# A change to a kernel

A Trainium2 kernel in raw Bass. Each change is traced through the code before it is run; then its result is given, and at the end why.

## The inputs

From the reference program:

~~~python
D_MODEL = 1024
BATCH = 1
SEQ = 512
DEPTH = 2
GRID_W = 64
CTX_LEN = 256
N_MIXERS = 3
RW_HEAD = 64
RW_HEADS = D_MODEL // RW_HEAD
RW_DECAY_LORA = 64
RW_AAA_LORA = 64
RW_GATE_LORA = 128
AT_HEAD = 128
AT_Q_HEADS = D_MODEL // AT_HEAD
AT_KV_HEADS = 2
Q_BLOCK = 128
ROPE_BASE = 10000.0
NA_HEAD = 64
NA_HEADS = D_MODEL // NA_HEAD
WIN_H = 8
WIN_W = 16
D_FF = -(-8 * D_MODEL // (3 * 256)) * 256
N_RWKV = len(range(0, DEPTH, N_MIXERS))
N_GQA = len(range(1, DEPTH, N_MIXERS))
N_NA = len(range(2, DEPTH, N_MIXERS))
RMS_EPS = 1e-6
LNX_EPS = 64e-5
NORM_EPS = 1e-12
kernel_name = "hybrid_rwkv7_gqa_natten_prefix_dit"
~~~

## The kernel

This version passes the check below. Parts that the changes do not touch are left out, as marked.

~~~python
import collections
from contextlib import ExitStack
import numpy as np
import concourse.bass as bass
from concourse import mybir
F32 = mybir.dt.float32
F32R = mybir.dt.float32r
ALU = mybir.AluOpType
ACT = mybir.ActivationFunctionType
AX = mybir.AxisListType.X
P = 128
D = 1024
CT = D // P
CTX, LAT = 256, 512
TOK = CTX + LAT
SEGS = ((0, CTX), (CTX, LAT))
HALF_TOK = TOK // 2
PAD = TOK + 1
PAD_BLOCKS = ((0, HALF_TOK + 2), (HALF_TOK + 1, HALF_TOK))
# ... lines 20 to 23 left out
NCH = TOK // CH
# ... lines 25 to 28 left out
PMODB, PC, PGQ, PGK = 0, 96, 112, 113
PMU = 114
# ... lines 31 to 34 left out
PKEEP, PHALF = PC, PC + CT
# ... lines 36 to 39 left out
        self.eng, self.sem, self.off, self.n, self.outer = eng, sem, 0, 0, []
# ... lines 41 to 51 left out
def signal(eng, ins, sem, value):
    ins.then_inc(sem, 1)
    eng.wait_ge(sem, value)
def need(eng, sem, n):
    if not isinstance(n, int) or n > 0:
        eng.wait_ge(sem, n)
# ... lines 58 to 65 left out
class Core:
# ... lines 67 to 69 left out
    def sb(self, name, shape):
        return self.ctx.enter_context(self.nc.sbuf_tensor(name, shape, F32))
    def sem(self, name):
        return self.ctx.enter_context(self.nc.semaphore(name))
# ... lines 74 to 81 left out
MOD_EARLY = 8
MOD_SHARE = 14
MOD_ROWS = 32
MOD_DEEP, MOD_PARTS = 2, 2
class Modulation:
    def __init__(self, c, ctx, d, name, deep, batches, parts, before=None):
# ... lines 88 to 92 left out
        self.loaded, (self.product, self.copied, self.turned, self.stored) = c.mod_loaded, c.mod_sems
# ... lines 94 to 110 left out
    def load(self, sp, n, i):
        piece = self.parts * (n - self.first) + i
        need(sp, self.product, self.done_pieces + piece - self.deep + 1)
        l, at = n // (MOD_BLOCKS // 2), n % (MOD_BLOCKS // 2) * MOD_W
        sp.dma_start(self.raw[piece % self.deep][:], self.src[l][:, self.tiles * i:self.tiles * (i + 1), at:at + MOD_W])\
            .then_inc(self.loaded[piece % self.deep], 16)
    def multiply(self, pe, n):
# ... lines 118 to 121 left out
        at = 2 * (MOD_SHARE - 1 - slot)
        for i in range(self.parts):
# ... lines 124 to 126 left out
            for j in range(self.tiles):
                k = self.tiles * i + j
                column = 32 * (k % 4)
# ... lines 130 to 140 left out
    def copy(self, act, batch):
        act.wait_ge(self.product, self.done_pieces + self.parts * (sum(self.batches[batch]) - self.first))
        need(act, self.turned, self.done_batches + batch)
        self.nc.scalar.copy(self.row[:], self.bank(batch)[:, 0:MOD_W]).then_inc(self.copied, 1)
    def store(self, dve, batch):
# ... lines 146 to 149 left out
        mod = by_block(c.mod[:].rearrange("p l m r -> p (l m) r")[:, 2 * first:2 * (first + count), :])
        turned = self.bank(batch)[:, MOD_W:MOD_W + 2 * MOD_ROWS].rearrange("p (q n r) -> p n q r", q=2, r=2)[:, 0:count]
        bias = c.par[:, PMODB + 2 * first:PMODB + 2 * (first + count)].unsqueeze(2).to_broadcast([P, 2 * count, 2])
        self.nc.vector.tensor_tensor(mod, turned, by_block(bias), ALU.add).then_inc(self.stored, 1)
    def gain(self, dve, l, kind, base, r):
# ... lines 155 to 161 stand in the diff
    with ExitStack() as ctx:
        sb = lambda n, s: ctx.enter_context(nc.sbuf_tensor(n, s, F32))
        sem = c.passing
# ... lines 165 to 168 left out
        mods = Modulation(c, ctx, d, "mod0", 8, ((0, MOD_EARLY),), 2)
        rows_loaded, first_loaded = [sem(f"par_loaded{n}") for n in range(3)], sem("ident_loaded")
        x_loaded = [sem("ctx_loaded"), sem("x_loaded")]
        rows_turned, rows_copied, consts, gated, less = (sem(n) for n in (
            "par_turned", "par_copied", "constants", "cond_silu", "less_made"))
        squared, rooted, inverted = (sem(n) for n in ("x_squared", "x_rooted", "x_inverted"))
# ... lines 175 to 182 stand in the diff
             row_of(d["c_ctx"]), d["at_gq"], d["at_gk"]],
# ... lines 184 to 187 left out
            + [d[n].rearrange("a (m p) -> (a m) p", p=P) for n in ("rw_lnx_g", "rw_lnx_b")],
# ... lines 189 to 195 stand in the diff
            at = 0
# ... lines 197 to 199 left out
        with nc.Block() as block:
            @block.sync
            def _(sp):
# ... lines 203 to 205 left out
                sp.dma_start(xt[:, 2:T, :], d["x"][0].rearrange("(t p) e -> p t e", p=P)).then_inc(x_loaded[1], 16)
# ... lines 207 to 209 left out
                for n in range(MOD_EARLY):
# ... lines 211 to 219 stand in the diff
            def _(pe):
# ... lines 221 to 249 left out
                turn_rows(1, c.bank[7])
# ... lines 251 to 266 stand in the diff
            def _(dve):
                v = nc.vector
                def copy_rows(n, at, bank, order):
                    dve.wait_ge(rows_turned, order)
                    v.tensor_copy(c.par[:, at:at + sizes[n]], bank[:, 0:sizes[n]]).then_inc(rows_copied, 1)
                v.memset(c.cond[:], 0.0).then_inc(consts, 1)
                v.memset(c.ones[:], 1.0).then_inc(consts, 1)
                v.memset(c.eps[:, 0:1], 1e-6).then_inc(consts, 1)
                v.memset(c.eps[:, 1:2], 64e-5).then_inc(consts, 1)
                for at in (0, CTX + 1, PAD + 1):
                    v.memset(a[:, :, at:at + 1], 0.0).then_inc(consts, 1)
                copy_rows(0, 0, c.bank[0], 1)
                dve.wait_ge(first_loaded, 16)
                v.tensor_reduce(c.fold[:], c.ident[:].rearrange("p (j m) -> p m j", m=MOD_ROWS), AX, ALU.add)\
                    .then_inc(consts, 1)
# ... lines 282 to 294 left out
                v.tensor_scalar(c.par[:, PLESS:PLESS + CT], c.par[:, PKA:PKA + CT], -1.0, 1.0, ALU.mult, ALU.add).then_inc(less, 1)
                dve.wait_ge(gated, 1)
# ... lines 297 to 328 stand in the diff
                act.wait_ge(rows_copied, 1)
                nc.scalar.activation(c.cond[:, :, 2 * MOD_SHARE - 2:2 * MOD_SHARE].rearrange("p k r -> p r k"),
                                     c.par[:, PC:PC + 16].rearrange("p (r k) -> p r k", k=CT), ACT.Silu).then_inc(gated, 1)
# ... lines 332 to 335 left out
                act.wait_ge(squared, T)
                nc.scalar.activation(std[:], squares[:], ACT.Sqrt, scale=1.0 / D, bias=c.eps[:, 0:1]).then_inc(rooted, 1)
# ... lines 338 to 352 stand in the diff
    LATENT, CONTEXT = 4, 5
# ... lines 354 to 378 left out
    def sums(self, pe):
# ... lines 380 to 406 left out
    def scale(self, dve, k):
# ... lines 408 to 410 left out
        for at, n in self.segs:
# ... lines 412 to 415 left out
    def shift(self, k, at):
        return self.c.mod[:, self.layer, 24 * self.kind + k, (1 if at == 0 else 0):(2 if at == 0 else 1)]
    def high(self, act, k):
        for q, (at, n) in enumerate(self.segs):
# ... lines 420 to 423 left out
        for q, (at, n) in enumerate(self.segs):
# ... lines 425 to 431 left out
        self.at, self.width, self.segs, self.sums, self.spread = at, width, segs, sums, spread
        self.cols = slice(at, at + width)
        self.blocks = range(at // P, (at + width) // P)
class HalvedNorm:
    def __init__(self, c, ctx, name, h, layer, kind, hi, lo, halves, plain=None):
        sem = lambda n: ctx.enter_context(c.nc.semaphore(f"{name}_{n}"))
# ... lines 438 to 444 left out
        self.normed, self.rounded, self.plain_made, self.rest = (each(n) for n in ("normed", "rounded", "plain", "rest"))
# ... lines 446 to 464 left out
    def sums(self, pe, b):
# ... lines 466 to 493 left out
    def scale(self, dve, k, b):
# ... lines 495 to 502 left out
        for at, n, r in side.segs:
# ... lines 504 to 507 left out
    def shift(self, k, r):
        return self.c.mod[:, self.layer, 24 * self.kind + k, r:r + 1]
    def high(self, act, k, b):
        act.wait_ge(self.normed[b], k + 1)
        for at, n, r in self.halves[b].segs:
# ... lines 513 to 520 left out
        for at, n, r in self.halves[b].segs:
# ... lines 522 to 556 left out
class SplitWeights:
# ... lines 558 to 561 left out
        self.loaded, (self.rounded, self.rest, self.product) = c.weight_sems[0:2], c.weight_sems[2:5]
        self.at, self.loads = c.weight_units, c.weight_loads
        c.weight_units, c.weight_loads = c.weight_units + units, [c.weight_loads[s] + loads[s] for s in range(2)]
    def free(self, sp, n):
        need(sp, self.rest, self.at + n - 1)
    def load(self, sp, n, s, src):
        self.free(sp, n)
        sp.dma_start(self.raw[s][:, 0:src.shape[1], :], src).then_inc(self.loaded[s], 16)
# ... lines 570 to 574 left out
    def subtract(self, eng, n, s, k_tiles):
        eng.wait_ge(self.rounded, self.at + n + 1)
        signal(eng, eng.tensor_tensor(self.lo[s][:, 0:k_tiles, :], self.raw[s][:, 0:k_tiles, :],
                                                 self.hi[s][:, 0:k_tiles, :].bitcast(F32), ALU.subtract), self.rest,
               self.at + n + 1)
# ... lines 580 to 587 left out
        mm = pe.matmul(out, a, b, start=(first and n == 0), stop=(last and n == 2), skip_group_check=onto)
    return mm
def rwkv_inputs(c, d, a, xx, pre, mix_lo0, w_raw, hidden, full, dram, mods_before):
    nc = c.nc
    with ExitStack() as ctx:
        sb = lambda n, s, dt=F32: ctx.enter_context(nc.sbuf_tensor(n, s, dt))
        done_before, sem = c.leave(), c.passing
        UNITS = 3 * CT
        HALF_K = CT // 2
# ... lines 597 to 605 stand in the diff
        mods = Modulation(c, ctx, d, "mod1", MOD_DEEP, batches, MOD_PARTS, mods_before)
        gains = sem("norm_gains")
# ... lines 608 to 612 left out
        shifted, mixed, mix_rounded, mix_rest = (sem(n) for n in ("shifted", "mixed", "mix_rounded", "mix_rest"))
# ... lines 614 to 618 left out
        evac_lat, evac_ctx, kept = sem("proj_lat_copied"), sem("proj_ctx_copied"), sem("rkv_stored")
# ... lines 620 to 632 left out
        def mods_of(n):
            count, steps = MOD_BLOCKS - MOD_EARLY, CT * (UNITS - 1)
            places = [(2 * b + 1) * steps // (2 * count) for b in range(count)]
            return [(MOD_EARLY + b, at % CT) for b, at in enumerate(places) if at // CT == n]
        def mixed_large(q, k):
# ... lines 638 to 651 stand in the diff
                def load_low(m):
                    need(sp, low_rest, CT * m)
# ... lines 654 to 657 left out
                        sp.dma_start(low_raw[:], small[m]).then_inc(low_loaded, 16)
                def load_mods(n):
# ... lines 660 to 666 stand in the diff
                    m, i = n // CT, n % CT
                    load(2 * n + 3)
# ... lines 669 to 672 left out
                    if n == UNITS - 1:
                        sp.wait_ge(mix_rest, UNITS)
                        sp.wait_ge(low_mix_rest, UNITS)
                        sp.wait_ge(kept, 16 * 2 * CT)
# ... lines 677 to 682 left out
                    sp.dma_start(dram[m][:, i, :], out(n)).then_inc(kept, 16)
                sp.wait_ge(kept, 16 * UNITS)
            @block.tensor
            def _(pe):
# ... lines 687 to 697 left out
                def mod(b):
# ... lines 699 to 713 stand in the diff
                                              (w_hi[part % 3][:, j, :], w_lo[part % 3][:, j, :]),
                                              (mix_hi[m % 2][:, k, at:at + width], mix_lo[m % 2][:, k, at:at + width]),
                                              k == 0, k == CT - 1)
                        if j == HALF_K - 1:
                            mm.then_inc(w_product, 1)
# ... lines 719 to 726 left out
            def _(dve):
# ... lines 728 to 738 stand in the diff
                    v.tensor_scalar(x[:, 0:CTX:CTX - 1], x[:, 0:CTX:CTX - 1], of[:, k, 1:2], None, ALU.add)
                    return v.tensor_scalar(x[:, CTX + 1:PAD:LAT - 1], x[:, CTX + 1:PAD:LAT - 1], of[:, k, 0:1], None, ALU.add)
                def fill(k):
                    for r, cols in SIDES:
                        ins = v.tensor_scalar(pre[:, k, cols], pre[:, k, cols], c.gain[:, 0, 0, r, k:k + 1],
                                              c.mod[:, 0, k, r:r + 1], ALU.mult, ALU.add)
                    signal(dve, ins, filled, k // 2 + 1)
                def first_edges(k):
                    if k % 2:
                        dve.wait_ge(filled_odd, k // 2 + 1)
                    at_edges(pre[:, k, :], first_edge, k).then_inc(mixed, 1)
# ... lines 750 to 752 left out
                def mix(out_, mu, k, done):
                    signal(dve, v.scalar_tensor_tensor(out_, xx[:, k, :], c.par[:, PMU + 8 * mu + k:PMU + 8 * mu + k + 1],
                                                       a[:, k, 1:PAD + 1], ALU.mult, ALU.add), mixed, done)
# ... lines 756 to 763 stand in the diff
                def rest_low(n, nth, step):
# ... lines 765 to 771 left out
                    signal(dve, v.tensor_tensor(low_mix_lo[:], full[1][:], low_mix_hi[:].bitcast(F32), ALU.subtract),
                           low_mix_rest, step + 1)
# ... lines 774 to 797 stand in the diff
                    if n < CT:
                        shift(n + 1)
# ... lines 800 to 807 left out
                    if m < 2 and not low_steps(n):
                        rest_large(m + 1, i)
                    for b, _ in mods_of(n):
# ... lines 811 to 817 stand in the diff
                dve.wait_ge(mods.stored, mods.done_batches + len(batches))
                for l in range(2):
                    for kind, base in ((0, PNM), (1, PNF)):
                        for r in range(2):
                            if l or kind:
                                mods.gain(v, l, kind, base, r).then_inc(gains, 1)
            @block.gpsimd
            def _(pool):
                nc.clear_and_free_semaphores(done_before)
            @block.scalar
# ... lines 828 to 840 stand in the diff
                    m, k = step // CT, step % CT
# ... lines 842 to 844 left out
                    act.wait_ge(mixed, mixed_low(n, nth) + 1)
                    need(act, low_product, step)
                    signal(act, nc.scalar.copy(low_mix_hi[:], full[1][:]), mix_rounded, mixed_low(n, nth) + 1)
                def fill(k):
                    for r, cols in SIDES:
                        ins = nc.scalar.activation(pre[:, k, cols], pre[:, k, cols], ACT.Identity, scale=c.gain[:, 0, 0, r, k:k + 1],
                                                   bias=c.mod[:, 0, k, r:r + 1])
                    ins.then_inc(filled_odd, 1)
# ... lines 853 to 859 stand in the diff
                        ins = nc.scalar.activation(a[:, k, cols], a[:, k, cols], ACT.Identity, scale=c.gain[:, 0, 0, r, k:k + 1],
                                                   bias=c.mod[:, 0, k, r:r + 1])
                    ins.then_inc(modulated, 1)
                def finish_low(m):
                    act.wait_ge(low_product, CT * (m + 1))
                    if m == 2:
                        act.wait_ge(kept, 16 * (UNITS - 2))
                    f = (ACT.Tanh, ACT.Copy, ACT.Sigmoid)[m]
                    for b, src, dst, width in PAD_PIECES:
# ... lines 869 to 883 stand in the diff
                    m, i = n // CT, n % CT
                    round_weights(2 * n + 2)
# ... lines 886 to 891 left out
                    for b, _ in mods_of(n):
# ... lines 893 to 899 stand in the diff
                    signal(act, ins, evac_ctx, n + 1)
                    if n in (CT, 2 * CT, UNITS - 1):
# ... lines 902 to 923 left out
def recurrence(c, d, dram, hidden, full):
    nc = c.nc
    with ExitStack() as ctx:
        sb = lambda n, s: ctx.enter_context(nc.sbuf_tensor(n, s, F32))
        done_before, sem = c.leave(), c.passing
# ... lines 929 to 945 left out
        keep = sb("keep", [P, TOK])
# ... lines 947 to 955 left out
        state, kept = [sb(f"state{q}", [P, 2, CH]) for q in range(2)], sb("state_kept", [P, 2, CH])
# ... lines 957 to 973 left out
        before = lambda e: ep[0][:, :, 0:CH] if e == 0 else ep[1][:, :, 1:]
        through = lambda e: ep[0][:, :, 1:] if e == 0 else ep[1][:, :, 0:CH]
# ... lines 976 to 1389 left out
        with nc.Block() as block:
            @block.sync
            def _(sp):
# ... lines 1393 to 1395 left out
                def load(t):
# ... lines 1397 to 1992 left out
        sem = lambda n: ctx.enter_context(c.nc.semaphore(f"{name}_{n}"))
# ... lines 1994 to 1998 left out
        self.rounded, self.rest, self.product = sem("weights_rounded"), sem("weights_rest"), sem("product")
# ... lines 2000 to 2004 left out
        self.w_hi, self.w_lo = ([sb(f"{n}{s}", F32R) for s in range(4)] for n in ("hi", "lo"))
# ... lines 2006 to 2078 left out
        bank, side = (2 * (m % 2) + b if m < 4 else 4 * b + m - 4), self.norm.halves[b]
        for at, n, r in side.segs:
# ... lines 2081 to 2085 left out
        def subtract(n):
            dve.wait_ge(self.rounded, n + 1)
            self.nc.vector.tensor_tensor(self.w_lo[n % 4][:], self.raw[n % 2][:], self.w_hi[n % 4][:].bitcast(F32), ALU.subtract)\
                .then_inc(self.rest, 1)
# ... lines 2090 to 2114 left out
            def _(sp):
                def pair(i):
                    for s in range(2):
                        cols = slice(s * P, s * P + P) if isinstance(i, int) else bass.ds((2 * i + s) * P, P)
                        if not isinstance(i, int):
                            w.load(sp, 2 * i + s, s, view[:, :, cols])
                by_two(sp, 0, CT // 2, pair)
            @block.tensor
            def _(pe):
                def pair(i):
                    for s in range(2):
                        n = 2 * i + s
                        pe.wait_ge(w.rest, w.at + n + 1)
                        need(pe, added, ns * (n - 1))
                        for k in range(CT):
                            for q, (at, width) in enumerate(blocks):
                                mm = three_passes(pe, c.bank[2 * s + q][:, 0:width], (w.hi[s][:, k, :], w.lo[s][:, k, :]),
                                                  (hi[:, k, at:at + width], lo[:, k, at:at + width]),
                                                  k == 0, k == CT - 1)
                        mm.then_inc(w.product, 1)
                by_two(pe, 0, CT // 2, pair)
            @block.scalar
            def _(act):
                def pair(i):
                    for s in range(2):
                        w.round(act, 2 * i + s, s, i, CT)
                        if not isinstance(i, int):
                            act.wait_ge(added, ns * (2 * i + s - 1))
                            norm.square(act, 2 * i + s - 2, s)
                by_two(act, 0, CT // 2, pair)
                norm.table(act)
            @block.gpsimd
            def _(pool):
                norm.clear(pool)
                with pool.Fori(1, CT // 2) as i:
                    for s in range(2):
                        norm.accumulate(pool, 2 * i + s - 2, s)
# ... lines 2152 to 2169 left out
def feed_forward(c, d, h, hi, lo, layer, segs, norm, following=None):
# ... lines 2171 to 2175 left out
    UP, UNITS = 2 * HT, 2 * HT + CT
# ... lines 2177 to 2179 left out
        sem = lambda n: ctx.enter_context(nc.semaphore(f"{name}_{n}"))
# ... lines 2181 to 2198 left out
            def _(sp):
                def tile(half, m, parity):
                    col = (half * HT + m) * P
                    cols = slice(col, col + P) if isinstance(m, int) else bass.ds(col, P)
                    for s in range(2):
                        w.load(sp, UNITS * half + 2 * m + s, s, up[s][:, :, cols])
                def outputs(half, j):
                    for s in range(2):
                        col = (2 * j + s) * P
                        cols = slice(col, col + P) if isinstance(j, int) else bass.ds(col, P)
                        w.load(sp, UNITS * half + UP + 2 * j + s, s, down[:, half * HT:(half + 1) * HT, cols])
                halves(sp, tile, outputs)
# ... lines 2211 to 2293 left out
            def _(pool):
                for s in range(2):
                    w.subtract(pool, s, s, CT)
                if following:
                    pool.wait_ge(norm.summed, norm.number + 1)
                    following.clear(pool)
                    with pool.Fori(1, CT // 2) as j:
                        for s in range(2):
                            following.accumulate(pool, 2 * j + s - 2, s)
            @block.vector
            def _(dve):
                def multiply(half, m, parity):
                    t = HT * half + m
                    dve.wait_ge(w.product, w.at + UNITS * half + 2 * m + 2)
                    dve.wait_ge(activated, t + 1)
                    for q, (at, width) in enumerate(blocks):
                        g = slice(at - at0, at - at0 + width)
                        ins = nc.vector.tensor_tensor(prod[:, g], c.bank[4 * parity + 2 + q][:, 0:width], silu[:, g], ALU.mult)
                    signal(dve, ins, multiplied, t + 1)
                    dve.wait_ge(g_rounded, t + 1)
                    at = bass.ds(m, 1) if not isinstance(m, int) else slice(m, m + 1)
                    flat = lambda g: g[:, at, :].rearrange("p o t -> p (o t)")
                    signal(dve, nc.vector.tensor_tensor(flat(g_lo), prod[:], flat(g_hi).bitcast(F32), ALU.subtract),
                           g_rest, t + 1)
# ... lines 2318 to 2353 left out
SLOTS = 4
PAIRS = FT // 2
HALF_K = CT // 2
# ... lines 2357 to 2366 left out
        self.total, self.at = {}, {}
# ... lines 2368 to 2374 left out
def feed_forward_seven(c, ctx, place, d, h, hi, lo, norm, before, following):
# ... lines 2376 to 2399 left out
    sem = lambda n: ctx.enter_context(nc.semaphore(f"ffn0_{n}"))
    sb = lambda n, s, dt=F32: place.enter_context(nc.sbuf_tensor(f"ffn0_{n}", s, dt))
    raw = [sb(f"raw{s}", [P, CT * 2 * P]) for s in range(2)]
    w_hi = [sb(f"w_hi{s}", [P, HALF_K, P], F32R) for s in range(SLOTS)]
# ... lines 2404 to 2406 left out
    with nc.sbuf_tensor("ffn0_operand", [P, CT, TOK], F32) as y:
# ... lines 2408 to 2414 left out
    sums = sb("sums", [P, 4, HALF_K, P])
# ... lines 2416 to 2419 left out
    summed, rounded, rest, product = (sem(n) for n in ("weight_sums", "weight_rounded", "weight_rest", "products"))
# ... lines 2421 to 2446 left out
        row, at = {"B11": (0, 0), "B12": (0, H), "B21": (1, 0), "B22": (1, H),
                   "T1": (0, 0), "T3": (0, H), "T4": (1, 0), "T2": (1, H)}[name]
# ... lines 2449 to 2556 left out
        part = PARTS - 1
# ... lines 2558 to 2583 left out
    class Part:
# ... lines 2585 to 2591 left out
        load = sum = round = low = normalize = plain_first = plain = silu = multiply = nothing
# ... lines 2593 to 2597 left out
    def sync(sp):
        class Sp(Part):
            def load(self, item):
# ... lines 2601 to 2617 left out
    def tensor(pe):
        class Pe(Part):
# ... lines 2620 to 2629 left out
                self.freed[self.use.at[("bank",) + key]] = (sem_of, n)
# ... lines 2631 to 2660 left out
            def multiply(self, unit, q):
                if unit == 1:
                    self.frees((1, q), dve_done, self.of("dve", 1, q))
                elif q == 0:
                    self.frees((unit, "P1"), dve_done, self.of("dve", unit, 0))
# ... lines 2666 to 2778 left out
    def vector(dve):
        v = nc.vector
        class Dve(Part):
# ... lines 2782 to 2822 left out
            def multiply(self, unit, q):
# ... lines 2824 to 2883 left out
    sem = lambda n: ctx.enter_context(nc.semaphore(n))
# ... lines 2885 to 2986 left out
        for part in (first, second):
# ... lines 2988 to 3015 left out
        for n, part in enumerate((first, second)):
# ... lines 3017 to 3060 left out
def attend(c, q, k, v, o_hi, o_lo, following, raw):
    nc = c.nc
    QT = LAT // P
    T = TOK // P
# ... lines 3065 to 3068 left out
    with ExitStack() as ctx:
        sb = lambda n, s: ctx.enter_context(nc.sbuf_tensor(n, s, F32))
        sem = lambda n: ctx.enter_context(nc.semaphore(n))
# ... lines 3072 to 3081 left out
        with nc.Block() as block:
            @block.sync
            def _(sp):
                for s in range(2):
                    sp.dma_start(raw[s][:], following[:, :, s * P:(s + 1) * P]).then_inc(c.weight_sems[s], 16)
# ... lines 3087 to 3133 left out
                def copy(n):
                    h, at = n // QT, n % QT * P
                    act.wait_ge(turned, n + 1)
                    need(act, out_ready, h - 1)
                    signal(act, nc.scalar.copy(pt[h % 2][:, :, at:at + P].rearrange("p (b s) t -> p b s t", b=2),
                                               c.banks[:, 4:6, 0:HALF].rearrange("p b (s t) -> p b s t", t=P)), copied, n + 1)
# ... lines 3140 to 3153 left out
            def _(dve):
# ... lines 3155 to 3161 left out
                def scale(n):
# ... lines 3163 to 3179 left out
def store(c, h, out):
    nc = c.nc
    T = LAT // P
    with ExitStack() as ctx:
# ... lines 3184 to 3186 left out
        with nc.Block() as block:
            @block.tensor
            def _(pe):
                for t in range(T):
                    for q in range(2):
                        n = 2 * t + q
                        if n >= 4:
                            pe.wait_ge(copied, n - 3)
                        for k in range(4):
                            mm = pe.transpose(c.bank[n % 4][:, k * P:(k + 1) * P],
                                              h[:, 4 * q + k, CTX + t * P:CTX + (t + 1) * P], c.ident[:])
                        mm.then_inc(turned, 1)
            @block.vector
            def _(dve):
                for n in range(2 * T):
                    dve.wait_ge(turned, n + 1)
                    nc.vector.tensor_copy(y[:, n // 2, 512 * (n % 2):512 * (n % 2) + 512], c.bank[n % 4][:])\
                        .then_inc(copied, 1)
            @block.sync
            def _(sp):
                for t in range(T):
                    sp.wait_ge(copied, 2 * t + 2)
                    sp.dma_start(rows[t], y[:, t, :]).then_inc(stored, 16)
                sp.wait_ge(stored, 16 * T)
def backbone(nc, d, out):
    with ExitStack() as ctx:
        c = Core(nc, ctx)
        c.banks = ctx.enter_context(nc.psum_tensor("banks", [P, 8, 512], F32))
        c.bank = [c.banks[:, n, :] for n in range(8)]
# ... lines 3216 to 3218 left out
        c.par, c.mod, c.gain = c.sb("par", [P, NPAR]), c.sb("mod", [P, 2, 48, 2]), c.sb("gain", [P, 2, 2, 2, CT])
        c.cond, c.eps = c.sb("cond", [P, CT, 2 * MOD_SHARE - 2 + MOD_ROWS]), c.sb("eps", [P, 2])
# ... lines 3221 to 3226 stand in the diff
        c.norms, c.norm_steps = 0, 0
        c.norm_sems = [c.sem(f"norm_{n}") for n in (
            "squared", "pooled", "summed", "rooted", "inverted", "spread", "normed", "rounded", "rest")]
        c.weight_sems = [c.sem(f"weights_{n}") for n in ("loaded0", "loaded1", "rounded", "rest", "product")]
        c.weight_units, c.weight_loads = 0, [0, 0]
        wide = lambda n, dt=F32: nc.sbuf_tensor(n, [P, CT, TOK], dt)
        with nc.sbuf_tensor("hidden", [P, 3, TOK], F32) as hidden, nc.sbuf_tensor("mix_full0", [P, PAD], F32) as full0, \
                nc.sbuf_tensor("mix_full1", [P, PAD], F32) as full1:
            full = (full0, full1)
            with nc.sbuf_tensor("shifted", [P, CT, PAD], F32) as xx, nc.sbuf_tensor("normed", [P, CT, PAD + 2], F32) as a, \
                    ExitStack() as ctx:
                with nc.sbuf_tensor("mix_unshifted", [P, CT, PAD], F32) as pre:
                    pass
                mix_lo0 = ctx.enter_context(nc.sbuf_tensor("mix_lo0", [P, CT, PAD], F32R))
                proj_raw = [ctx.enter_context(nc.sbuf_tensor(f"proj_raw{s}", [P, CT // 2, P], F32)) for s in range(3)]
                mods = opening(c, d, a, xx, pre, proj_raw, spill)
# ... lines 3243 to 3246 left out
        with wide("operand_hi", F32R) as hi, wide("operand_lo", F32R) as lo, ExitStack() as ctx:
# ... lines 3248 to 3256 left out
            with nc.sbuf_tensor("q_heads", [P, HEADS, LAT], F32) as q, nc.sbuf_tensor("k_heads", [P, KV_HEADS, TOK], F32) as k, \
                    nc.sbuf_tensor("v_rows", [P, TOK // P, KV_HEADS * P], F32) as v:
# ... lines 3259 to 3262 left out
                        def _(sp):
                            out_proj.sync(sp)
                            ffn.sync(sp)
                            proj.sync(sp, ffn.up_done)
                        @block.tensor
                        def _(pe):
                            out_proj.tensor(pe)
                            ffn.tensor(pe)
                            proj.tensor(pe)
                        @block.scalar
                        def _(act):
                            first_round, ffn_scalar = ffn.scalar(act, proj.first_round)
                            out_proj.scalar(act, first_round)
                            ffn_scalar()
                            proj.scalar(act)
                        @block.gpsimd
                        def _(pool):
                            nc.clear_and_free_semaphores(c.leave())
                            out_proj.gpsimd(pool, ffn.first_low)
                            ffn.gpsimd(pool, proj.first_low)
                            proj.gpsimd(pool)
                        @block.vector
                        def _(dve):
                            out_proj.vector(dve)
                            last_add = ffn.vector(dve)
                            proj.vector(dve, last_add)
# ... lines 3289 to 3297 left out
def shape_tables():
# ... lines 3299 to 3308 left out
    keep = np.broadcast_to(np.arange(TOK) % CH != 0, (P, TOK)).astype(f)
# ... lines 3310 to 3338 left out
~~~

## The check

Each version is built for the chip and then run in the instruction-level simulator with its race detector on. The run must end, and the outputs must be finite and agree with the reference within bounds. A version can fail by a data race, a semaphore race, a deadlock, NaN or inf, wrong values, a read of memory that it has not written, or a refusal by the build. The simulator fills memory that was never written with NaN and refuses most reads of bytes that still belong to an earlier tile.

## Change 1, to the kernel above

~~~diff
--- before.py
+++ after.py
@@ -155,7 +155,6 @@
         c = self.c
         return dve.scalar_tensor_tensor(c.gain[:, l, kind, r, :], c.mod[:, l, 24 * kind + 8:24 * kind + 16, r], 1.0,
                                         c.par[:, base + 8 * l:base + 8 * l + 8], ALU.add, ALU.mult)
-KEPT = 4
 def opening(c, d, a, xx, pre, first_weights, spilled):
     nc = c.nc
     T = TOK // P
@@ -175,8 +174,7 @@
         scaled = [sem(f"x_was_scaled{n}") for n in range(2)]
         turned, raw_copied = sem("tokens_turned"), sem("x_channels_copied")
         s_turned, xs_copied, gains = sem("xs_turned"), sem("xs_copied"), sem("norm0_gains")
-        first_sum, sums, differed, kept, premixed = (sem(n) for n in (
-            "first_neighbours", "neighbours", "neighbour_difference", "own_part", "mixed_unshifted"))
+        sums, kept, premixed = (sem(n) for n in ("neighbours", "own_part", "mixed_unshifted"))
         row_of = lambda x: x.rearrange("(m p) -> m p", p=P)
         lists = [
             [d["mod_b"].rearrange("l (m p) -> (l m) p", p=P), d["c"].rearrange("b (m p) -> (b m) p", p=P),
@@ -189,7 +187,7 @@
             [d[n].rearrange("a (m p) -> (a m) p", p=P) for n in ("norm_mix", "norm_ffn")],
         ]
         sizes = [114, 120, 32]
-        OWN = (range(0, 3), range(3, T))
+        OWN = (range(0, 4), range(4, T))
         lat_bank = lambda k: c.bank[(4 + k) % 6]
         scaled_bank = lambda k: c.bank[4 - 2 * (k % 3):6 - 2 * (k % 3)]
         def rows_load(eng, n):
@@ -211,9 +209,9 @@
                     for i in range(2):
                         mods.load(sp, n, i)
                 wr = d["rw_wr"][0].rearrange("(k p) e -> p k e", p=P)
-                for part in range(2):
-                    sp.dma_start(first_weights[part][:], wr[:, CT // 2 * part:CT // 2 * (part + 1), 0:P])\
-                        .then_inc(c.weight_sems[part], 16)
+                for part in range(3):
+                    n, k = part // 2, CT // 2 * (part % 2)
+                    sp.dma_start(first_weights[part][:], wr[:, k:k + CT // 2, n * P:n * P + P]).then_inc(c.first_weights[part], 16)
                 sp.wait_ge(raw_copied, 4 + CT)
                 sp.dma_start(spilled, h[:]).then_inc(c.spilled, 16)
             @block.tensor
@@ -251,16 +249,13 @@
                 turn_rows(2, c.bank[6])
                 pe.wait_ge(gated, 1)
                 pe.wait_ge(rows_copied, 3)
-                mods.multiply(pe, 0)
-                mods.multiply(pe, 1)
                 pe.wait_ge(raw_copied, 4 + CT)
                 for n in range(2):
                     pe.wait_ge(scaled[n], len(OWN[n]))
                 for k in range(CT):
                     turn_scaled(k)
-                    if k % 2:
-                        mods.multiply(pe, 2 + k // 2)
-                mods.multiply(pe, 6)
+                    if k:
+                        mods.multiply(pe, k - 1)
                 mods.multiply(pe, 7)
                 mods.turn(pe, 0)
             @block.vector
@@ -297,32 +292,17 @@
                 first = c.par[:, PMU:PMU + CT]
                 v.tensor_scalar(c.par[:, PKEEP:PKEEP + CT], first, -1.0, 1.0, ALU.mult, ALU.add).then_inc(less, 1)
                 signal(dve, v.tensor_scalar(c.par[:, PHALF:PHALF + CT], first, 0.5, None, ALU.mult), less, 3)
+                dve.wait_ge(consts, 8)
                 for k in range(CT):
-                    if k == 0:
-                        dve.wait_ge(consts, 8)
-                        dve.wait_ge(xs_copied, 1)
-                        signal(dve, v.tensor_tensor(xx[:, 0, :], a[:, 0, 0:PAD], a[:, 0, 2:PAD + 2], ALU.add), first_sum, 1)
-                    else:
-                        dve.wait_ge(sums, k)
-                    if k < KEPT:
-                        signal(dve, v.scalar_tensor_tensor(xx[:, k, :], xx[:, k, :], 0.5, a[:, k, 1:PAD + 1], ALU.mult,
-                                                           ALU.subtract), differed, k + 1)
-                        own, factor = a[:, k, 1:PAD + 1], PMU
-                    else:
-                        dve.wait_ge(kept, k - KEPT + 1)
-                        own, factor = pre[:, k, :], PHALF
-                    v.scalar_tensor_tensor(pre[:, k, :], xx[:, k, :], c.par[:, factor + k:factor + k + 1], own,
+                    dve.wait_ge(xs_copied, k + 1)
+                    signal(dve, v.tensor_tensor(xx[:, k, :], a[:, k, 0:PAD], a[:, k, 2:PAD + 2], ALU.add), sums, k + 1)
+                    dve.wait_ge(kept, k + 1)
+                    v.scalar_tensor_tensor(pre[:, k, :], xx[:, k, :], c.par[:, PHALF + k:PHALF + k + 1], pre[:, k, :],
                                            ALU.mult, ALU.add).then_inc(premixed, 1)
                 mods.store(dve, 0)
                 dve.wait_ge(mods.stored, 1)
                 for r in range(2):
                     mods.gain(v, 0, 0, PNM, r).then_inc(gains, 1)
-            @block.gpsimd
-            def _(pool):
-                pool.wait_ge(consts, 8)
-                for k in range(1, CT):
-                    pool.wait_ge(xs_copied, k + 1)
-                    nc.gpsimd.tensor_tensor(xx[:, k, :], a[:, k, 0:PAD], a[:, k, 2:PAD + 2], ALU.add).then_inc(sums, 1)
             @block.scalar
             def _(act):
                 act.wait_ge(consts, 8)
@@ -338,15 +318,19 @@
                 act.wait_ge(inverted, 1)
                 for t in OWN[1]:
                     nc.scalar.activation(xs[:, t, :], xt[:, t, :], ACT.Identity, scale=std[:, t:t + 1]).then_inc(scaled[1], 1)
+                def keep(k):
+                    if k == 0:
+                        act.wait_ge(less, 3)
+                    act.wait_ge(xs_copied, k + 1)
+                    nc.scalar.activation(pre[:, k, :], a[:, k, 1:PAD + 1], ACT.Identity, scale=c.par[:, PKEEP + k:PKEEP + k + 1])\
+                        .then_inc(kept, 1)
                 for k in range(CT):
                     act.wait_ge(s_turned, k + 1)
                     nc.scalar.copy(a[:, k, 1:CTX + 1], scaled_bank(k)[0][:, 0:CTX])
                     nc.scalar.copy(a[:, k, CTX + 2:TOK + 2], scaled_bank(k)[1][:, 0:LAT]).then_inc(xs_copied, 1)
-                act.wait_ge(less, 3)
-                act.wait_ge(xs_copied, CT)
-                for k in range(KEPT, CT):
-                    nc.scalar.activation(pre[:, k, :], a[:, k, 1:PAD + 1], ACT.Identity, scale=c.par[:, PKEEP + k:PKEEP + k + 1])\
-                        .then_inc(kept, 1)
+                    if k:
+                        keep(k - 1)
+                keep(CT - 1)
                 mods.copy(act, 0)
         return mods
 class Norm:
@@ -597,9 +581,7 @@
         mix_hi1, mix_lo1 = sb("mix_hi1", [P, CT, PAD], F32R), sb("mix_lo1", [P, CT, PAD], F32R)
         w_hi = [sb(f"proj_hi{s}", [P, HALF_K, P], F32R) for s in range(3)]
         w_lo = [sb(f"proj_lo{s}", [P, HALF_K, P], F32R) for s in range(3)]
-        w_loaded, (w_rounded, w_rest, w_product) = [*c.weight_sems[0:2], sem("proj_loaded2")], c.weight_sems[2:5]
-        w_at, w_loads = c.weight_units, [*c.weight_loads, 0]
-        c.weight_units, c.weight_loads = c.weight_units + 2 * UNITS, [n + 2 * UNITS // 3 for n in c.weight_loads]
+        w_loaded, (w_rounded, w_rest, w_product) = c.first_weights, (sem(f"proj_{n}") for n in ("rounded", "rest", "product"))
         low_raw = sb("low_rank_raw", [P, CT, P])
         low_hi, low_lo = sb("low_rank_hi", [P, 2, P], F32R), sb("low_rank_lo", [P, 2, P], F32R)
         batches = [(n, min(MOD_SHARE, MOD_BLOCKS - n)) for n in range(MOD_EARLY, MOD_BLOCKS, MOD_SHARE)]
@@ -638,14 +620,19 @@
             return CT * q + k + sum(len(low_steps(n)) for n in range(CT * (q - 1) + k)) if q else k
         def mixed_low(n, nth):
             return CT + min(n + 1, 2 * CT) + sum(len(low_steps(u)) for u in range(n)) + nth
-        def column(t, k):
-            return t[:, k, :]
+        def split(part):
+            return part - 1
+        def used(part):
+            return HALF_K * (part + 1) if part < 2 else part + 7
         with nc.Block() as block:
             @block.sync
             def _(sp):
                 def load(part):
                     if part < 2 * UNITS:
-                        need(sp, w_rest, w_at + part - 2 if part > 2 else 0)
+                        if part < 5:
+                            sp.wait_ge(w_product, used(part - 3))
+                        else:
+                            sp.wait_ge(w_rest, split(part - 3))
                         n, k = part // 2, HALF_K * (part % 2)
                         tile = n % CT
                         sp.dma_start(w_raw[part % 3][:], large[n // CT][:, k:k + HALF_K, tile * P:tile * P + P])                            .then_inc(w_loaded[part % 3], 16)
@@ -660,7 +647,6 @@
                     for b, _ in mods_of(n) if n < UNITS else []:
                         for i in range(MOD_PARTS):
                             mods.load(sp, b, i)
-                load(2)
                 load_low(0)
                 load_mods(0)
                 for n in range(UNITS):
@@ -699,15 +685,29 @@
                     mods.multiply(pe, b)
                     if mods.opens(b) and b > MOD_EARLY:
                         mods.turn(pe, mods.batch_of(b) - 1)
-                for n in range(UNITS):
+                def first_unit():
+                    for k in range(CT):
+                        part, j = k // HALF_K, k % HALF_K
+                        if j == 0:
+                            pe.wait_ge(w_loaded[part], 16)
+                        pe.wait_ge(mixed, k + 1)
+                        for b, (at, width) in enumerate(PAD_BLOCKS):
+                            mm = pe.matmul(c.bank[b][:, 0:width], w_raw[part][:, j, :], pre[:, k, at:at + width],
+                                           start=(k == 0), stop=(k == CT - 1))
+                        mm.then_inc(w_product, 1)
+                        for b, at in mods_of(0):
+                            if at == k:
+                                mod(b)
+                first_unit()
+                for n in range(1, UNITS):
                     m, i, s = n // CT, n % CT, n % 2
                     need(pe, evac_lat, n - 1)
                     need(pe, evac_ctx, n - 1)
                     for k in range(CT):
                         part, j = 2 * n + k // HALF_K, k % HALF_K
                         if j == 0:
-                            pe.wait_ge(w_rest, w_at + part + 1)
-                        if i == 0:
+                            pe.wait_ge(w_rest, split(part))
+                        if i == 0 or n == 1:
                             pe.wait_ge(mix_rest, CT * m + k + 1)
                         for b, (at, width) in enumerate(PAD_BLOCKS):
                             mm = three_passes(pe, c.bank[2 * s + b][:, 0:width],
@@ -728,11 +728,11 @@
                 v = nc.vector
                 def subtract(part):
                     if part < 2 * UNITS:
-                        dve.wait_ge(w_rounded, w_at + part + 1)
+                        dve.wait_ge(w_rounded, split(part))
                         signal(dve, v.tensor_tensor(w_lo[part % 3][:], w_raw[part % 3][:], w_hi[part % 3][:].bitcast(F32),
-                                                    ALU.subtract), w_rest, w_at + part + 1)
+                                                    ALU.subtract), w_rest, split(part))
                 def shift(k):
-                    if KEPT <= k < CT:
+                    if k < CT:
                         v.scalar_tensor_tensor(xx[:, k, :], xx[:, k, :], 0.5, a[:, k, 1:PAD + 1], ALU.mult, ALU.subtract)\
                             .then_inc(shifted, 1)
                 def at_edges(x, of, k):
@@ -756,8 +756,10 @@
                 def mix_large(q, k):
                     mix(full[0][:], MU_LARGE[q], k, mixed_large(q, k) + 1)
                 def rest_large(q, k):
-                    if q and k == 0:
-                        need(dve, w_product, w_at + 2 * CT * (q - 1) if q > 1 else 0)
+                    if q == 0:
+                        dve.wait_ge(w_product, k + 1)
+                    elif q > 1 and k == 0:
+                        dve.wait_ge(w_product, used(2 * CT * (q - 1) - 1))
                     dve.wait_ge(mix_rounded, mixed_large(q, k) + 1)
                     signal(dve, v.tensor_tensor(mix_lo[q % 2][:, k, :], full[0][:] if q else pre[:, k, :],
                                                 mix_hi[q % 2][:, k, :].bitcast(F32), ALU.subtract), mix_rest, CT * q + k + 1)
@@ -774,24 +776,15 @@
                 signal(dve, v.tensor_scalar(edge[:], c.mod[:, 0, 0:CT, :], -0.5, None, ALU.mult), edges_made, 1)
                 signal(dve, v.tensor_tensor(first_edge[:], edge[:], c.par[:, PMU:PMU + CT].unsqueeze(2).to_broadcast([P, CT, 2]),
                                             ALU.mult), edges_made, 2)
-                fill(0)
-                first_edges(0)
-                fill(2)
-                first_edges(1)
-                first_edges(2)
-                rest_large(0, 0)
-                subtract(0)
-                rest_large(0, 1)
-                for k in range(2, CT, 2):
-                    if k + 2 < CT:
-                        fill(k + 2)
-                    first_edges(k + 1)
-                    if k + 2 < CT:
-                        first_edges(k + 2)
+                for k in range(0, CT, 2):
+                    fill(k)
+                    if k:
+                        first_edges(k - 1)
+                    first_edges(k)
+                first_edges(CT - 1)
+                shift(0)
+                for k in range(CT):
                     rest_large(0, k)
-                    if k == 2:
-                        subtract(1)
-                    rest_large(0, k + 1)
                 for n in range(UNITS):
                     m, i = n // CT, n % CT
                     subtract(2 * n + 2)
@@ -811,7 +804,7 @@
                         if mods.opens(b) and b > MOD_EARLY:
                             mods.store(dve, mods.batch_of(b) - 1)
                     subtract(2 * n + 3)
-                    dve.wait_ge(w_product, w_at + 2 * n + 2)
+                    dve.wait_ge(w_product, used(2 * n + 1))
                     need(dve, kept, 16 * (n - 1))
                     signal(dve, v.tensor_copy(out(n)[:, HALF_TOK:TOK], c.bank[2 * (n % 2) + 1][:, 0:HALF_TOK]), evac_lat, n + 1)
                 mods.store(dve, len(batches) - 1)
@@ -828,13 +821,14 @@
             def _(act):
                 def round_weights(part):
                     if part < 2 * UNITS:
-                        act.wait_ge(w_loaded[part % 3], 16 * (w_loads[part % 3] + part // 3 + 1))
-                        need(act, w_product, w_at + part - 2 if part > 2 else 0)
-                        signal(act, nc.scalar.copy(w_hi[part % 3][:], w_raw[part % 3][:]), w_rounded, w_at + part + 1)
+                        act.wait_ge(w_loaded[part % 3], 16 * (part // 3 + 1))
+                        if part > 4:
+                            act.wait_ge(w_product, used(part - 3))
+                        signal(act, nc.scalar.copy(w_hi[part % 3][:], w_raw[part % 3][:]), w_rounded, split(part))
                 def round_large(q, k):
                     act.wait_ge(mixed, mixed_large(q, k) + 1)
                     if q > 1 and k == 0:
-                        act.wait_ge(w_product, w_at + 2 * CT * (q - 1))
+                        act.wait_ge(w_product, used(2 * CT * (q - 1) - 1))
                     signal(act, nc.scalar.copy(mix_hi[q % 2][:, k, :], full[0][:] if q else pre[:, k, :]), mix_rounded,
                            mixed_large(q, k) + 1)
                 def round_low(n, nth, step):
@@ -853,7 +847,7 @@
                 def modulate(k):
                     if k >= CT:
                         return
-                    need(act, shifted, k - KEPT + 1)
+                    act.wait_ge(shifted, k + 1)
                     for r, cols in SIDES:
                         nc.scalar.activation(xx[:, k, cols], xx[:, k, cols], ACT.Identity, scale=c.gain[:, 0, 0, r, k:k + 1])
                     for r, cols in ((1, slice(1, CTX + 1)), (0, slice(CTX + 2, PAD + 1))):
@@ -869,15 +863,14 @@
                         nc.scalar.activation(hidden[:, m, dst:dst + width], c.bank[4 + b][:, src:src + width], f)\
                             .then_inc(small_copied, 1)
                 fill(1)
-                round_weights(0)
+                fill(3)
                 round_large(0, 0)
+                fill(5)
                 round_large(0, 1)
-                for k in range(2, CT, 2):
-                    fill(k + 1)
-                    if k == 2:
-                        round_weights(1)
+                round_large(0, 2)
+                fill(7)
+                for k in range(3, CT):
                     round_large(0, k)
-                    round_large(0, k + 1)
                 modulate(0)
                 act.wait_ge(c.spilled, 16)
                 for n in range(UNITS):
@@ -893,7 +886,7 @@
                         if mods.closes(b):
                             mods.copy(act, mods.batch_of(b))
                     round_weights(2 * n + 3)
-                    act.wait_ge(w_product, w_at + 2 * n + 2)
+                    act.wait_ge(w_product, used(2 * n + 1))
                     need(act, kept, 16 * (n - 1))
                     for b, src, dst, width in PAD_PIECES[0:2]:
                         ins = nc.scalar.copy(out(n)[:, dst:dst + width], c.bank[2 * (n % 2)][:, src:src + width])
@@ -3221,6 +3214,7 @@
         rkv_dram = [nc.dram_tensor(n, [P, CT, TOK], F32, kind="Internal").ap() for n in ("r_all", "k_all", "v_all", "mixed_all")]
         spill = nc.dram_tensor("residual", [P, CT, TOK], F32, kind="Internal").ap()
         latent = SEGS[1:]
+        c.first_weights = [c.sem(f"proj_loaded{s}") for s in range(3)]
         c.spilled, c.first_loaded = c.sem("tokens_spilled"), c.sem("first_pair_loaded")
         c.mod_loaded = [c.sem(f"mod_loaded{s}") for s in range(8)]
         c.mod_sems = [c.sem(f"mod_{n}") for n in ("product", "row_copied", "turned", "stored")]
~~~

### Trace

1. Hunks in order.
   - `KEPT = 4` goes.
   - `opening` drops `first_sum` and `differed`; `sums` becomes a DVE semaphore.
   - `OWN` becomes 4 and 2 tiles.
   - The sync queue preloads three half-tiles of `wr` and increments `c.first_weights[0..2]`.
   - On PE, modulation blocks 0..6 follow `turn_scaled(1..7)`.
   - DVE makes every neighbour sum, and Pool's block goes. ACT's `keep(k)` covers all k, interleaved with the copies.
   - `rwkv_inputs`: own `w_rounded`, `w_rest`, `w_product`; counters `split` and `used`; `load(2)` goes.
   - PE's unit 0 becomes `first_unit`, on raw `w_raw` and `pre` into banks 0 and 1; unit 1 waits on `mix_rest`.
   - DVE and ACT prologues are reordered, weight parts 0 and 1 are no longer split, and `shift`/`modulate` cover all k.
   - `backbone` makes three lasting semaphores.

2. Does the shorter opening still order its data? Removing Pool's block removes its waits on `consts` 8 and `xs_copied`. DVE now has `dve.wait_ge(consts, 8)` once and `dve.wait_ge(xs_copied, k + 1)` per k. The printed constants are cond, ones, two eps, three edge columns and `fold`: 8. At k=0 DVE sums `a[:, 0, 0:769]` and `a[:, 0, 2:771]`, covering zero columns 0, 257 and 770, then waits on `sums` 1 through `signal`. At k=7 it waits on `xs_copied` 8 and `sums` 8. Closed.

3. Who writes `pre[:, k, :]` before DVE reads it? ACT's `keep(k)` writes it and increments `kept`; DVE waits on `kept, k + 1`. `keep(0)` waits on `less` 3, which counts PLESS, PKEEP and PHALF, so the factors exist. PKEEP overlays PC, which the Silu reads; `dve.wait_ge(gated, 1)` stands before these writes. `keep(k)` also waits on `xs_copied` k+1 on its own queue. ACT runs k=0 copy, k=1 copy, keep(0), ..., k=7 copy, keep(6), keep(7): eight increments. The formula is PKEEP·own + PHALF·sum = (1−mu)·own + mu/2·sum, equal to the old own + mu·(sum/2 − own).

4. Can PE and the sync queue block each other in the opening? The modulation raw buffers hold 8 pieces, so blocks 0..3 load freely and block 4 needs products. PE reaches `multiply(0)` after `turn_scaled(1)`, which needs `scaled` 4 and 2 and `raw_copied` 12. The x loads precede the modulation loads on the queue. Order is 0..6 inside, then 7. DVE's loop over `OWN[0]` is left out; PE waits on `len(OWN[n])`, matching ACT's printed loop over `OWN[1]`. No cycle appears.

5. Are the new weight counters right? `first_unit` increments `w_product` once per k, to 8; each later part increments once, so part 2 gives 9 = `used(2)` and part 3 gives 10. `used(0)` = 4 and `used(1)` = 8 match. `split(2)` = 1 is the first rounding and the first rest. Loads:
   - part 3 reuses slot 0 after `w_product` 4;
   - part 4 reuses slot 1 after 8;
   - part 5 waits on `w_rest` 1, which follows both readers of part 2.
   - part 47 waits on `split(44)` = 43.
   
   Rounding part 3 needs slot 0's semaphore at 32: 16 from the opening, 16 from that load. Parts 3 and 4 write fresh `w_hi` slots; part 5 waits on `used(2)` = 9. Each slot's next DMA is issued only after the previous one was consumed, so two DMAs do not share a count in flight; the Trainium skill's DMA page warns of exactly that case. Closed.

6. `pre` and `mix_lo0` occupy the same bytes: `mix_unshifted` is released at `pass` and `mix_lo0` is allocated next. Does `rest_large(0, k)` overwrite `pre[k]` under PE? It now waits on `w_product` k+1. At k=0, the increment rides on the second block's last matmul; PE matmuls complete in program order by the skill's TensorE page, so both reads are done. ACT's read of `pre[k]` ends before `mix_rounded`, also awaited. At k=7 the wait is 8. Closed.

7. Does PE read a finished `pre[k]`? It waits on `mixed` k+1. DVE issues `first_edges` 0,1,...,7 in order; odd k first waits on `filled_odd` 1..4, so ACT's fill is covered. The operands are both F32; widths 386 and 384 fit a 512-word bank. `start` is at k=0 for each bank. The gap column was written by the full-width DVE pass in the opening.

8. Deadlock in the prologues? ACT: fill 1, 3, round 0 (`mixed` 1), fill 5, rounds 1 and 2 (`mixed` 3), fill 7, rounds 3..7. DVE's edge 5 needs fill 5, which needs only edge 0; edge 7 needs fill 7, which needs edge 2. `shift(0)` precedes `rest_large`, so `modulate(0)` on ACT passes. PE needs only opening loads for parts 0 and 1. If MOD_BLOCKS is 48, as `c.mod`'s 48 entries for each of two layers suggest at two entries a block, `mods_of(0)` gives steps 2 and 6. The second block's pieces are freed by PE's product at k=2, independent of sync's later `load(3)`.

9. Does unit 0 lose low-rank work that the old PE loop did? The definition of `low_steps` is left out. The printed condition `if m < 2 and not low_steps(n): rest_large(m + 1, i)` shows some early unit has no such step, and the finishes at 8, 16 and 23 fit steps beginning at unit 1. That fits an empty unit 0 but does not prove it.

10. Units afterwards: unit 1 waits on `mix_rest` 1..8 and `w_rest` 1 and 2; DVE subtracts part 3 before copying out unit 0, whose wait is `used(1)` = 8. Unit 12 waits on `w_rest` 23 and 24, made by parts 24 and 25. Unit 23 copies out at `used(47)` = 54. For q=2, k=0 the reuse wait is `used(15)` = 22, all of units 0..7. `shift` supplies the halved difference to all k: k=0 in the prologue, 1..7 in units 0..6, and `modulate(k)` waits on `shifted` k+1.

11. Do later weights miscount? `c.weight_sems` are no longer raised here, and `weight_units` and `weight_loads` stay zero, so `SplitWeights` starts from zero consistently. The new lasting semaphores are not among the passing ones cleared by Pool.

12. No fault follows from the printed lines. The riskiest access is PE's raw read of `pre` beside DVE's overwrite through `mix_lo0`; `dve.wait_ge(w_product, k + 1)` closes it. The residual risk is the hidden `low_steps(0)` and other left-out users. The forecast is a pass.

Verdict before the run: it passes the check (chance of passing: 83 in 100).

### Result

The version passed the check. It also gave the right result on a Trainium2 chip.

## Why change 1 passed

A near version failed with a data race:

~~~text
RaceCondition: Single-core race (core 0)
READ(mix_unshifted) without proper synchronization with prior op WRITE(mix_unshifted) which is Activation instruction #36, but this READ is only synchronized with Activation instructions through #35.
Prior Instruction I-3352 : ACT Activation out=[dt.float32@mix_unshifted_set+769:[[6152, 128], [1, 257]]] in=[dt.float32@mix_unshifted_set+769:[[6152, 128], [1, 257]], dt.float32@mod_set+3:[[192, 128], [1, 1]], dt.float32@gain_set+9:[[64, 128], [1, 1]], 0] func=ActivationFunctionType.Identity 
[cut]
~~~

From that version to this one:

~~~diff
--- before.py
+++ after.py
@@ -779,7 +779,7 @@
                 for k in range(0, CT, 2):
                     fill(k)
-                    first_edges(k)
                     if k:
                         first_edges(k - 1)
+                    first_edges(k)
                 first_edges(CT - 1)
                 shift(0)
~~~

`mixed` counts finished edge steps; it does not name k. PE's `first_unit` waits on `mixed` k+1 before it reads `pre[:, k, :]`, and ACT's `round_large(0, k)` uses the same count. The count is a valid guard only if the edge steps are issued in the order 0, 1, ..., 7. The line that keeps this is `first_edges(k - 1)` standing before `first_edges(k)`: `first_edges(1)` waits on `filled_odd` 1, so `mixed` 2 implies that ACT's fill of tile 1 is done.

The near version issued edge 0, then 2, then 1. Its `mixed` 2 was met by edge 2, an even step with no wait on `filled_odd`. A reader of tile 1 could then pass before ACT's fill. The message fits: the prior write starts at `mix_unshifted_set+769`, which is tile 1 (769 columns per tile), covers 257 columns, uses `mod_set+3` (k=1, r=1), and is not covered by the reader's synchronisation, which ends one Activation earlier. The message is cut and does not name the reader; PE's matmul at k=1 fits. ACT's `round_large(0, 1)` does not: by then ACT has waited, through `signal`, on `mix_rounded` 1, which its own copy after `fill(1)` raises.

The deciding rule, that a counting wait proves only which increments came first, comes from the code; the message confirms it.

The trace in hindsight. The forecast was right. Step 7 decided it: "DVE issues `first_edges` 0,1,...,7 in order; odd k first waits on `filled_odd` 1..4". That is the property the near version broke, though step 12 ranked the `mix_lo0` overwrite as riskier.



Step 4 rested on the left-out `OWN[0]` loop, step 8 on a guessed MOD_BLOCKS, and step 9 on the left-out `low_steps`. The pass shows that none of these hides a fault the check could see; the values of MOD_BLOCKS and `low_steps(0)` remain unprinted. The chip's right result was stated separately.

To carry over. When a change reorders steps that share one counting semaphore, check that the increments still come in the order that readers assume when they wait on k+1, and that each step's own wait on the other engine still lies behind that count.
